# A change to a kernel

A Trainium2 kernel in raw Bass. Each change is traced through the code before it is run; then its result is given, and at the end why.

## The inputs

From the reference program:

~~~python
D_MODEL = 2048
BATCH = 1
SEQ = 256
DEPTH = 1
N_MEM = 256
D_MIX = D_MODEL
GROUP_W = D_MIX // 4
GLA_HEADS = 4
GLA_DV = GROUP_W // GLA_HEADS
GLA_DK = GLA_DV // 2
GLA_QK = GLA_HEADS * GLA_DK
GLA_V = GLA_HEADS * GLA_DV
GLA_RANK = 16
GLA_GATE_NORM = 16.0
GLA_CHUNK = 64
FNET_GROUPS = 4
FNET_CH = GROUP_W // FNET_GROUPS
HY_W = GROUP_W
HY_ORDER = 2
HY_BANDS = 16
HY_EMB = 2 * HY_BANDS + 1
HY_FFN = 64
HY_DECAY_SLOW = -math.log(1e-2) / 1.5
HY_DECAY_FAST = -math.log(1e-2) / 0.3
SC_W = GROUP_W
SHORT_W = 3
IN_SPLITS = (GLA_QK, GLA_QK, GLA_V, GLA_V, 2 * GLA_RANK, GROUP_W, 3 * HY_W, 3 * SC_W)
D_IN = 2 * GLA_QK + 2 * GLA_V + 2 * GLA_RANK + GROUP_W + 3 * HY_W + 3 * SC_W
XA_HEADS = 4
XA_HD = D_MODEL // XA_HEADS
D_FF = ((8 * D_MODEL // 3 + 255) // 256) * 256
EPS = 1e-6
DEPTH_2 = 2
CHUNK = 64
Q_BLOCK = 128
N_A = DEPTH_2 // 2
N_B = DEPTH_2 - N_A
CONV_E = D_MODEL
CONV_WIDTH = 31
DIFF_HEADS = 8
DIFF_HEAD_DIM = 128
DIFF_V = DIFF_HEADS * 2 * DIFF_HEAD_DIM
def setup_inputs(seed=0):
    out = dict(first_inputs(seed))
    for name, value in second_inputs(seed + 1).items():
        if name != "x":
            out[name + "_2"] = value
    return out
def setup_inputs(seed=0):
    import zlib
    import numpy as np
    out = dict(_drawn_inputs(seed))
    spreads = {}
    factors = {'gla_gk_b': 4.565,
     'gla_norm_g': 8.0,
     'hy_ffn_b1': 8.0,
     'hy_ffn_b2': 7.66,
     'hy_sin_freq': 8.0,
     'grp_norm_g': 3.203,
     'mem_norm_g': 8.0,
     'a_norm_g_2': 4.831,
     'a_dw_b_2': 2.892,
     'a_ln_g_2': 6.014,
     'a_ln_b_2': 6.394,
     'kv_norm_g_2': 5.857,
     'k_norm_g_2': 8.0,
     'b_norm_g_2': 6.071,
     'b_q_norm_g_2': 8.0,
     'b_subln_g_2': 8.0}
    for name, (base, spread) in spreads.items():
        noise = np.random.default_rng([zlib.crc32(name.encode()), seed]).standard_normal(out[name].shape)
        drawn = base * np.exp(spread * noise) if base else spread * noise
        out[name] = __import__('jax').numpy.asarray(drawn.astype(out[name].dtype))
    for name, factor in factors.items():
        out[name] = (out[name] * factor).astype(out[name].dtype)
    return out
~~~

## The kernel

This version passes the check below. Parts that the changes do not touch are left out, as marked.

~~~python
import math
import numpy as np
import concourse.bass as bass
from concourse import mybir
F32 = mybir.dt.float32
F32R = mybir.dt.float32r
U32 = mybir.dt.uint32
AF = mybir.ActivationFunctionType
AL = mybir.AluOpType
AX = mybir.AxisListType
P = 128
T = 256
D = 2048
# ... lines 14 to 32 left out
class Signals:
    def __init__(self, nc):
        self.nc, self.sems, self.count, self.at, self.counting = nc, {}, {}, {}, True
# ... lines 36 to 39 left out
    def done(self, kind, *key, by=1):
        self.count[kind] = self.count.get(kind, 0) + by
        if self.counting:
            assert not key or (kind,) + key not in self.at, (kind, key)
            self.at[(kind,) + key] = self.count[kind]
        return self.sem(kind), by
    def landed(self, kind, *key):
        return self.done(kind, *key, by=16)
    def of(self, kind, *key):
        return self.sem(kind), 1 if self.counting else self.at[(kind,) + key]
# ... lines 50 to 61 left out
    def wait_ge(self, sem, value):
        if self.seen.get(sem.name, 0) < value:
            self.seen[sem.name] = value
            self.e.wait_ge(sem, value)
    def matmul(self, o, l, r, start, stop):
        return self.e.matmul(o, l, r, start=start, stop=stop, skip_group_check=True)
# ... lines 68 to 70 left out
        return self.e.activation(o, i, func, scale=scale, **kw)
    def tensor_copy(self, o, i):
        return self.e.tensor_copy(o, i)
    def tensor_tensor(self, o, a, b, op):
        return self.e.tensor_tensor(o, a, b, op)
    def tensor_scalar(self, o, a, s1, op0, s2=None, op1=None):
        if op1 is None:
            return self.e.tensor_scalar(o, a, s1, None, op0)
        return self.e.tensor_scalar(o, a, s1, s2, op0, op1)
# ... lines 80 to 97 left out
        self.signals, self.banks, self.held, self.at = signals, banks, [], {}
# ... lines 99 to 101 left out
        self.at[key] = n % len(self.banks)
        free = self.held[n - len(self.banks)] if n >= len(self.banks) else None
        return self.ap(key), self.signals.of(*free) if free else (self.signals.sem("w_used"), 0)
    def ap(self, key):
        return self.banks[self.at.get(key, 0)]
    def begin(self):
        self.held = []
def kc(ap, c=T):
    return ap.rearrange("p (k c) -> p k c", c=c)
def flat(ap):
    return ap.rearrange("p a c -> p (a c)")
def f(ap):
    return ap.bitcast(F32)
def build_program(nc, I, C, out):
    S = Signals(nc)
    done, landed, of, now = S.done, S.landed, S.of, S.now
    base = (nc.sbuf_base + 31) // 32 * 32
    def at(name, kb, shape, dt=F32):
        return nc.alloc_sbuf_tensor_at(name, [P] + shape, dt, offset=base + int(kb * KB))
    X = at("X", 0, [2, D])
# ... lines 122 to 129 left out
    AR = 122
# ... lines 131 to 137 left out
    HX = at("HX", AR + 50, [2, 2, 512])
# ... lines 139 to 167 left out
    XK, XV = at("XK", AR + 32, [16, T]), at("XV", AR + 48, [2, D])
    XM, QX = at("XM", AR + 64, [2, D]), at("QX", AR + 64, [16, T])
    MEMT = at("MEMT", AR + 48, [16, T])
    NT = at("NT", AR + 80, [2, 512])
# ... lines 172 to 174 left out
    GT, AC = at("GT", AR + 48, [2, 512]), at("AC", AR + 52, [2, 512])
# ... lines 176 to 184 left out
    XD = at("XD", AR + 64, [2, D])
    Dhi, Dlo = at("Dhi", AR + 16, [16, T], F32R), at("Dlo", AR + 32, [16, T], F32R)
    DKT, DV = at("DKT", AR, [16, T]), at("DV", AR + 48, [2, D])
# ... lines 188 to 203 stand in the diff
    banks = [nc.alloc_psum_tensor(f"ps{i}", [P, 512], F32) for i in range(8)]
    pairs = [(banks[0], banks[1]), (banks[2], banks[3])]
    pa, pb = Ring(S, banks[4:6]), Ring(S, banks[6:8])
# ... lines 207 to 214 left out
    def gain(name, k=0):
        g, r = where[name]
        return GC[:, g, r + k:r + k + 1]
# ... lines 218 to 291 left out
        elif name not in TOGETHER.values():
# ... lines 293 to 305 left out
    def full(name):
        return of("w_used", ends[name] - 1)
# ... lines 308 to 312 left out
    def evicted(name):
        by = chunks[number[name]][0]
        return of("evict_" + by, number[name])
# ... lines 316 to 329 left out
    def put(name, j, *steps):
        behind.setdefault((name, j), []).extend(steps)
    def put_each(name, j, steps):
        for n, step in enumerate(steps):
            if step:
                put(name, j + n, step)
# ... lines 336 to 389 left out
    put_each(("mo", 2), 2, [("memT", k) for k in range(0, 12, 2)])
    put_each(("mo", 3), 0, [("memT", 12), ("memT", 14)])
    put(("mo", 3), 2, ("lambda",))
    put(("mo", 3), 6, ("spread",))
    for i in range(4):
# ... lines 395 to 406 stand in the diff
        put_each(n, 4, [("x3T", 4 * i), ("x3T", 4 * i + 2)])
    for i in range(11):
        n = ("down", 0, 0) if i == 5 else ("down", 6, 0) if i == 10 else ("gate", i + 1)
        put(n, -1, ("swap", "ff", i))
        put(n, 5, ("ffT", i))
    for i in range(4):
        n = ("down", 6, i + 1) if i < 3 else ("cb", 0)
        put(n, -1, ("swap", "x4", i))
        put_each(n, 4, [("x4T", 4 * i), ("x4T", 4 * i + 2)])
    put_each(("cb", 0), 2, [("x4scale", 0), ("x4scale", 1), ("x4sq", 0), ("x4sq", 1), ("x4r",)])
# ... lines 417 to 449 left out
    out_put(97, ("zT", 3))
# ... lines 451 to 454 left out
    for i, n, j, *slots in ((0, ("co", 1), 6, (("co", 2), 2), (("co", 2), 3)), (1, ("co", 2), 3, (("co", 2), 7), (("co", 3), 0)),
                            (2, ("co", 3), 0, (("co", 3), 4), (("co", 3), 5)), (3, ("dk", 0), -1, (("dk", 0), 4), (("dk", 0), 5))):
        put(n, j, ("swap", "x5", i))
        for k, slot in zip((4 * i, 4 * i + 2), slots):
            put(*slot, ("x5T", k), *([("x5bT", k)] if i < 3 else []))
# ... lines 460 to 472 stand in the diff
            if what != "ds":
                diff_put(s + lag, (what, n))
        diff_put(s, ("ds", n))
    for h in range(8):
        s = (44, 47, 50, 53, 59, 62, 66, 68)[h]
# ... lines 478 to 492 stand in the diff
            b, free = pa.take(key, freed_by)
            e.wait_ge(*free)
# ... lines 495 to 500 left out
        def turn_pair(stage, k0, event, buf):
            for q in range(2):
                turn((stage, k0 + 2 * q), (event, k0 + 2 * q), lambda t, j: buf[:, t, (2 * q + j) * P:(2 * q + j + 1) * P])
# ... lines 504 to 539 left out
        def gates(d):
# ... lines 541 to 543 left out
            e.wait_ge(*evicted("lr"))
# ... lines 545 to 560 left out
        def states(d):
            order = (0, 1, 2) if d == 0 else (3, 2, 1)
            e.wait_ge(*of("kn", d))
            e.wait_ge(*evicted("v"))
# ... lines 565 to 606 left out
        def fnet1(g):
            b, free = pa.take(("fnet1", g), ("fnet1", g))
            e.wait_ge(*free)
            e.wait_ge(*evicted("fnet"))
# ... lines 611 to 622 left out
                e.matmul(o, buf[:, s * P:(s + 1) * P], CC[:, 0, :], True, False)
                i = e.matmul(o, buf[:, T + s * P:T + (s + 1) * P], CC[:, 1, :], False, True)
            i.then_inc(*done("pb", ("fy", g)))
        def attend(h):
# ... lines 627 to 636 stand in the diff
            b, free = pb.take(("atto", k), ("T_lo", "xo", k))
            e.wait_ge(*free)
            e.wait_ge(*of("att_T", h))
            e.wait_ge(*evicted(("xkv", 7)))
# ... lines 641 to 644 left out
            i.then_inc(*done("pb", ("atto", k)))
# ... lines 646 to 671 left out
        def diff_scores(n):
# ... lines 673 to 676 left out
            e.wait_ge(*of("dqT", 2 * h))
            e.wait_ge(*of("dkT", 2 * h))
# ... lines 679 to 693 left out
        def diff_out(n):
# ... lines 695 to 698 left out
            e.wait_ge(*evicted(("dv", 3)))
# ... lines 700 to 702 left out
        def step(what, *a):
# ... lines 704 to 728 left out
            elif what == "qkT":
                e.wait_ge(*of("d_id", 0))
                e.wait_ge(*evicted("qk"))
# ... lines 732 to 751 left out
                fnet1(k)
            elif what == "fnet2":
                fnet2(k)
# ... lines 755 to 764 stand in the diff
                attend(k)
            elif what == "attT":
                e.wait_ge(*of("att_p", k))
                turn(("attT", k), ("att_T", k), lambda t, mt: EX[:, t * T + mt * P:t * T + (mt + 1) * P])
            elif what == "atto":
                attend_out(*a)
            elif what == "yT":
                e.wait_ge(*evicted(("ca", k)))
                turn_pair("yT", 4 * k, "yT", TB)
            elif what == "zT":
                e.wait_ge(*evicted(("cz", k)))
                turn_pair("zT", 4 * k, "zT", TB)
# ... lines 777 to 786 left out
                stats_part()
            elif what == "stats":
# ... lines 789 to 800 stand in the diff
                diff_turn(k)
            elif what == "do":
# ... lines 803 to 847 left out
        for h, (name, part, _) in enumerate(line):
# ... lines 849 to 861 left out
            else:
                e.wait_ge(*of(*lo_event(h)))
                if k == 0 and c >= 2:
                    e.wait_ge(*evicted(list(number)[c - 2]))
                for j in range(ks):
                    kk = seq[k + j]
                    e.wait_ge(*of("T_lo", stage, (r0 // P if stage == "ff" else 0) + kk // 2 * 2))
# ... lines 869 to 890 left out
    def split_slot(stage, k):
        if (stage, k) == ("mix", 8):
            return 0
        return k if stage != "ff" or k < 24 else k - 24
    def act_program(engine):
        e = Engine(engine)
        def t_hi(stage, k, ring, kind, key):
            b, n = flat(LAID[stage][:, k:k + 2, :]) if stage in LAID else ring.ap(key), split_slot(stage, k)
            hi = EHI if (stage, k) == ("mix", 8) else SPLIT[stage][0]
            e.wait_ge(*(of(f"d_{stage}T{k // 4}", 0) if stage in LAID else of(kind, key)))
            if stage in GAIN:
                e.activation(hi[:, n, :], b[:, 0:T], scale=GAIN[stage](k))
                i = e.activation(hi[:, n + 1, :], b[:, T:2 * T], scale=GAIN[stage](k + 1))
            else:
                i = e.activation(hi[:, n:n + 2, :], kc(b[:, :]))
            i.then_inc(*done("T_hi", stage, k))
# ... lines 907 to 914 stand in the diff
        def evict_copy(name, dst, func=AF.Copy, scale=None):
            ps = psum(name)
            e.wait_ge(*full(name))
            e.activation(dst(0), ps[0], func, scale=scale[:, 0:1])
            e.activation(dst(1), ps[1], func, scale=scale[:, 1:2]).then_inc(*evict(name))
        def evict_squares(name, stage, i):
            ps, ss, c = psum(name), cols(("add", stage), 8), slice(i * 512, (i + 1) * 512)
            e.wait_ge(*of("x_add", stage, i, 0))
            e.activation(ps[0], X[:, 0, c], AF.Square, accum_out=ss[:, i:i + 1])
            e.wait_ge(*of("x_add", stage, i, 1))
            e.activation(ps[1], X[:, 1, c], AF.Square, accum_out=ss[:, 4 + i:5 + i]).then_inc(*evict(name))
        def evict_head_squares(name, i, wait):
            ps, rd = psum(name), cols(("r", "x5"), 2)
            e.wait_ge(*wait)
            e.wait_ge(*full(name))
            e.wait_ge(*of("rstd", "x5"))
            for h in range(2):
                e.activation(ND[:, h, :], ps[h], AF.Square, scale=rd[:, h:h + 1]).then_inc(*done("head_sq", name, h))
        def evict_chunk(name):
# ... lines 934 to 938 left out
            elif kind == "scb":
                evict_copy(name, lambda h: MIX[:, h, 1536:2048], scale=r1)
            elif kind in ("hy0", "hy1", "hy2", "scc"):
                n = ("hy0", "hy1", "hy2", "scc").index(kind)
                e.wait_ge(*(of("short", n - 1, 2) if n else of("window", 1, 1)))
                evict_copy(name, lambda h: U[:, h, :], scale=r1)
            elif kind == "qk":
                e.wait_ge(*of("normed", 3))
                evict_copy(name, lambda h: QK[:, h, :], scale=r1)
            elif kind == "v":
                evict_copy(name, lambda h: VV[:, h, :], scale=r1)
            elif kind == "fnet":
                evict_copy(name, lambda h: FU[:, h, :], scale=r1)
            elif kind == "mo":
                evict_squares(name, "x2", i)
# ... lines 954 to 967 stand in the diff
            elif kind == "gate":
                e.wait_ge(*of("rstd", "x3"))
                if i:
                    e.wait_ge(*evicted(("up", i - 1)))
                evict_copy(name, lambda h: GT[:, h, :], AF.Silu, r3)
            elif kind == "down" and name[1] == 6:
                evict_squares(name, "x4", i)
# ... lines 975 to 979 left out
            elif kind == "cz":
                e.wait_ge(*of("pa", ("zT", 4 * i - 2) if i else ("yT", 14)))
                evict_copy(name, lambda h: TB[:, h, :], AF.Silu, ra)
# ... lines 983 to 995 stand in the diff
            e.wait_ge(*of("pa", ("gates", d)))
            if d:
                e.wait_ge(*of("decay_exp", 0, "dk"))
            for p_ in range(2):
                s = slice(p_ * T, (p_ + 1) * T)
                i = e.activation(BB[:, s], b[:, s], AF.Abs, bias=gain("gkb", 2 * d + p_))
            i.then_inc(*done("gate_abs", d))
            e.wait_ge(*of("gate_abs", d))
            e.activation(BB[:, :], BB[:, :], AF.Exp, scale=-1.0).then_inc(*done("gate_exp", d))
# ... lines 1005 to 1007 left out
        def decay_exps(d):
# ... lines 1009 to 1011 left out
            e.activation(X2[:, :], X1[:, :], AF.Exp, scale=-1 / 16).then_inc(*done("decay_exp", d, "ks"))
            e.wait_ge(*of("decay_exp", d, "ks"))
            e.activation(X1[:, :], X1[:, :], AF.Exp, scale=1 / 16).then_inc(*done("decay_exp", d, "qs"))
            e.wait_ge(*of("decay_arg", d, "kd"))
            e.activation(KD[d][:, :], KD[d][:, :], AF.Exp, scale=1 / 16).then_inc(*done("decay_exp", d, "kd"))
            e.activation(QE[d][:, :], BB[:, :], AF.Exp, scale=1 / 16).then_inc(*done("decay_exp", d, "qe"))
            e.activation(DK[:, d, :, :], BB[:, :].rearrange("p (a n c) -> p a n c", a=2, c=64)[:, :, :, end], AF.Exp, scale=1 / 16) \
                .then_inc(*done("decay_exp", d, "dk"))
# ... lines 1020 to 1029 left out
        def silu_y(q):
            e.wait_ge(*of("normalised", q))
            if q in (3, 4):
                e.wait_ge(*of("zT", 14))
# ... lines 1034 to 1039 left out
        def y_hi(q):
            e.wait_ge(*of("gate_z", 2 * q))
            e.activation(Chi[:, 2 * q:2 * q + 2, :], kc(y_bank(q)[:, :])).then_inc(*done("T_hi", "y", 2 * q))
        def step(what, *a):
# ... lines 1044 to 1067 left out
            elif what == "window":
# ... lines 1069 to 1075 left out
                e.activation(WIN[t][:, :], DEC[:, :], AF.Exp, scale=ALT[:, t, 64:65]).then_inc(*done("window", k, t))
# ... lines 1077 to 1114 left out
            elif what == "mixT":
                if k != 8:
                    e.wait_ge(*full("fnet"))
                e.wait_ge(*of("d_g1", 0))
                t_hi("mix", k, pa, "pa", ("mix", k))
            elif what == "memsq":
                e.wait_ge(*of("d_m", 1))
                for t in range(2):
                    e.activation(XM[:, t, :], MEM[:, t, :], AF.Square, accum_out=cols(("ss", "mem"), 2)[:, t:t + 1]) \
                        .then_inc(*done("mem_sq", t))
# ... lines 1125 to 1137 left out
            elif what == "atto":
                n = 4 * k + 2 * a[1]
                e.wait_ge(*full(("xkv", 7)))
                t_hi("xo", n, pb, "pb", ("atto", n))
            elif what == "x3T":
                e.wait_ge(*full(("xq", 3)))
                moved_hi("x3", k)
            elif what == "ffT":
                e.wait_ge(*full(("xo", 3) if k < 6 else ("down", 0, 3)))
                for q in (0, 2):
                    moved_hi("ff", 4 * k + q)
            elif what == "x4T":
                e.wait_ge(*full(("up", 10)))
# ... lines 1151 to 1156 left out
            elif what == "yT":
                e.wait_ge(*full(("down", 6, 3)))
                for q in (4 * k, 4 * k + 2):
                    e.wait_ge(*of("pa", ("yT", q)))
                    e.activation(YT[:, q:q + 2, PAD:PAD + T], kc(pa.ap(("yT", q))[:, :])).then_inc(*done("yT", q))
            elif what == "zT":
                for q in (4 * k, 4 * k + 2):
                    e.wait_ge(*of("pa", ("zT", q)))
                    e.activation(ZT[:, q:q + 2, 0:T], kc(pa.ap(("zT", q))[:, :])).then_inc(*done("zT", q))
            elif what == "tap0":
                tap0(k)
            elif what == "copy":
                e.wait_ge(*of("tap", 2 * k + 1, CW - 1))
                e.activation(CV[:, 2 * k:2 * k + 2, :], kc(pb.ap(("taps", k))[:, :])).then_inc(*done("copied", k))
            elif what == "provisional":
                e.wait_ge(*of("pa", ("provisional",)))
                e.activation(MU[:, :], pa.ap(("provisional",))[:, 0:T], scale=1.0 / (4 * P)).then_inc(*done("provisional", 0))
# ... lines 1174 to 1179 left out
            elif what == "stats":
# ... lines 1181 to 1183 left out
                e.activation(DIAG[:, 1, :], IDN[:, :], scale=dm[:, 1:2]).then_inc(*done("diag_mean", 0))
            elif what == "spread_rstd":
# ... lines 1186 to 1188 left out
                e.activation(DIAG[:, 3, :], IDN[:, :], scale=rs[:, 1:2]).then_inc(*done("diag_rstd", 0))
# ... lines 1190 to 1193 left out
            elif what == "x5T":
                e.wait_ge(*full(("cz", 3)))
# ... lines 1196 to 1242 left out
    def dve_program(engine):
        e = Engine(engine)
        def t_lo(stage, k, ring, key):
# ... lines 1246 to 1251 left out
            else:
                i = e.tensor_tensor(lo[:, n:n + 2, :], kc(b[:, :]), f(hi[:, n:n + 2, :]), AL.subtract)
            i.then_inc(*done("T_lo", stage, k))
        def moved_lo(stage, k):
            home = "x5" if stage == "x5b" else stage
            (hi, lo), n = SPLIT[stage], split_slot(stage, k)
            e.wait_ge(*of("T_hi", stage, k))
            for j in range(2):
                o, m, h = by_block(lo[:, n + j, :]), moved(home, k + j), by_block(f(hi[:, n + j, :]))
                if stage in GAIN:
                    i = e.stt(o, m, GAIN[stage](k + j), h, AL.mult, AL.subtract)
                else:
                    i = e.tensor_tensor(o, m, h, AL.subtract)
            i.then_inc(*done("T_lo", stage, k))
# ... lines 1266 to 1279 stand in the diff
            ps, c = psum(name), slice(i * 512, (i + 1) * 512)
            e.wait_ge(*full(name))
            for h in range(2):
                e.tensor_tensor(X[:, h, c], ps[h], X[:, h, c], AL.add).then_inc(*done("x_add", stage, i, h))
            if i == 3:
                e.wait_ge(*evicted(name))
                e.reduce(cols(("ss", stage), 2), kc(cols(("add", stage), 8), 4), AL.add).then_inc(*done("x_ss", stage))
        def head_norm(name):
            ps, rd = psum(name), cols(("r", "x5"), 2)
            ss, r = cols(("head_ss", name[1] % 2), 8), cols(("head_r", name[1] % 2), 8)
            for h in range(2):
                e.wait_ge(*of("head_sq", name, h))
                e.reduce(ss[:, 4 * h:4 * h + 4], heads(ND[:, h, :]), AL.add).then_inc(*done("head_sum", name, h))
# ... lines 1293 to 1301 left out
        def evict_chunk(name):
# ... lines 1303 to 1307 left out
            elif kind == "sch":
                e.wait_ge(*of("rstd", "x1"))
                e.wait_ge(*evicted("scc"))
                e.wait_ge(*full(name))
# ... lines 1312 to 1314 left out
            elif kind == "lr":
                e.wait_ge(*of("normed", 3))
                e.wait_ge(*of("rows", 0))
                e.wait_ge(*full(name))
# ... lines 1319 to 1322 left out
            elif kind == "xo":
                e.wait_ge(*of("x_add", "x2", 3, 1))
# ... lines 1325 to 1328 left out
            elif kind == "up":
                e.wait_ge(*of("rstd", "x3"))
                e.wait_ge(*evicted(("gate", i)))
                e.wait_ge(*full(name))
                e.stt(AC[:, 0, :], ps[0], r3[:, 0:1], GT[:, 0, :], AL.mult, AL.mult)
                e.stt(AC[:, 1, :], ps[1], r3[:, 1:2], GT[:, 1, :], AL.mult, AL.mult).then_inc(*evict(name))
            elif kind == "down" and name[1] == 0:
                c = slice(i * 512, (i + 1) * 512)
                e.wait_ge(*of("x_add", "x3", 3, 1))
                e.wait_ge(*full(name))
                e.tensor_tensor(X[:, 0, c], ps[0], X[:, 0, c], AL.add)
                e.tensor_tensor(X[:, 1, c], ps[1], X[:, 1, c], AL.add).then_inc(*evict(name))
            elif kind == "down":
                e.wait_ge(*evicted(("down", 0, 3)))
# ... lines 1343 to 1345 left out
            elif kind == "ca":
                ra = cols(("r", "x4b"), 2)
                e.wait_ge(*of("ra", 0))
                e.wait_ge(*evicted(("cb", i)))
                e.wait_ge(*full(name))
# ... lines 1351 to 1360 left out
            elif kind == "do":
                c = slice(i * 512, (i + 1) * 512)
                e.wait_ge(*of("x_add", "x5", 3, 1))
                e.wait_ge(*full(name))
                e.tensor_tensor(X[:, 0, c], ps[0], X[:, 0, c], AL.add).then_inc(*done("fin", i))
                e.tensor_tensor(X[:, 1, c], ps[1], X[:, 1, c], AL.add).then_inc(*evict(name))
# ... lines 1367 to 1410 left out
        def short(i, s):
            dst = (mixslice(2), HX[:, 0, :, :], HX[:, 1, :, :], mixslice(1))[i]
# ... lines 1413 to 1454 left out
            e.tensor_tensor(mixslice(2)[:, t, :], pb.ap(("back", o, t))[:, :], HX[:, o, t, :], AL.mult).then_inc(*done("back", o, t))
# ... lines 1456 to 1561 left out
        def gate_z(q):
            w = kc(y_bank(q)[:, :])
            e.wait_ge(*of("silu_y", q))
            e.wait_ge(*of("zT", 2 * q))
            e.tensor_tensor(w, w, ZT[:, 2 * q:2 * q + 2, :], AL.mult).then_inc(*done("gate_z", 2 * q))
        def y_lo(q):
            s = slice(2 * q, 2 * q + 2)
            e.wait_ge(*of("T_hi", "y", 2 * q))
            e.tensor_tensor(Clo[:, s, :], kc(y_bank(q)[:, :]), f(Chi[:, s, :]), AL.subtract).then_inc(*done("T_lo", "y", 2 * q))
# ... lines 1571 to 1581 left out
        def step(what, *a):
# ... lines 1583 to 1649 left out
                e.wait_ge(*of("d_g1", 0))
                t_lo("mix", k, pa, ("mix", k))
            elif what == "memT":
# ... lines 1653 to 1663 stand in the diff
                e.reduce(mx, kc(b[:, :]), AL.max).then_inc(*done("att_step"))
                e.wait_ge(*now("att_step"))
                e.tensor_scalar(mx, mx, -XSC, AL.mult).then_inc(*done("att_max", k))
# ... lines 1667 to 1671 left out
            elif what == "attT":
                if k:
                    e.wait_ge(*of("pb", ("atto", 4 * k - 2)))
                e.wait_ge(*of("pa", ("attT", k)))
                e.tensor_copy(PT, pa.ap(("attT", k))[:, :]).then_inc(*done("att_T", k))
            elif what == "atto":
                t_lo("xo", 4 * k + 2 * a[1], pb, ("atto", 4 * k + 2 * a[1]))
# ... lines 1679 to 1686 left out
            elif what == "x4scale":
                e.wait_ge(*of("rstd", "x4"))
                e.wait_ge(*of("swapped", "x4", 3))
                e.wait_ge(*of("d_fg", 0))
                e.stt(X[:, k, :], X[:, k, :], cols(("r", "x4"), 2)[:, k:k + 1], FG[:, :], AL.mult, AL.mult).then_inc(*done("x4_scaled", k))
            elif what == "x4r":
                ra = cols(("r", "x4b"), 2)
                e.wait_ge(*of("rstd", "x4b"))
                e.tensor_tensor(ra, ra, cols(("r", "x4"), 2), AL.mult).then_inc(*done("ra", 0))
# ... lines 1696 to 1709 left out
            elif what == "x5T":
                moved_lo("x5", k)
            elif what == "x5bT":
                moved_lo("x5b", k)
# ... lines 1714 to 1723 stand in the diff
                e.reduce(cols(("dmax", k % 4), 2), pa.ap(("ds", k))[:, 0:2 * nk].rearrange("p (m c) -> p m c", m=2), AL.max, negate=True) \
                    .then_inc(*done("diff_max", k))
            elif what == "dp":
# ... lines 1727 to 1732 left out
            elif what == "gated":
                s = slice(k * T, (k + 1) * T)
                e.wait_ge(*of("diff_o", 2 * k + 1))
                e.wait_ge(*evicted(("dz", k // 2)))
# ... lines 1737 to 1755 left out
    def pool_program(engine):
# ... lines 1757 to 1762 left out
        def load_taps(i, src, c0):
            e.wait_ge(*(of("short", i - 1, 2) if i else of("pb", ("spectrum", 1, 1))))
            e.dma_start(CWB[:, :, :], src[0, :, c0:c0 + 512].partition_broadcast(P)).then_inc(*landed("d_cw", i))
        def shift(i, name):
            e.wait_ge(*evicted(name))
            e.dma_start(UP[1:P, :, :], U[0:P - 1, :, :]).then_inc(*landed("d_u", i, 0))
            e.dma_start(UP[0:1, 1, :], U[P - 1:P, 0, :]).then_inc(*landed("d_u", i, 1))
            e.wait_ge(*of("edge", i))
            e.dma_start(UN[0:P - 1, 0, :], U[1:P, 0, :]).then_inc(*landed("d_u", i, 2))
            e.dma_start(UN[P - 1:P, 0, :], U[0:1, 1, :]).then_inc(*landed("d_u", i, 3))
            e.dma_start(UN[0:P - 1, 1, :], U[1:P, 1, :]).then_inc(*landed("d_u", i, 4))
# ... lines 1774 to 1776 left out
        def evict_chunk(name):
# ... lines 1778 to 1785 left out
            elif kind == "qk":
                e.wait_ge(*of("normed", 3))
                e.dma_start(RST[:, :], C["reset"]).then_inc(*landed("d_gk", "reset"))
                e.memset(GKW[0:32, :, :], 0.0).then_inc(*done("gk_zero", 0))
                e.wait_ge(*of("gk_zero", 0))
                e.dma_start(GKW[0:16, 0, :], I["gla_gk_w"][0, 0]).then_inc(*landed("d_gk", 1))
                e.dma_start(GKW[16:32, 1, :], I["gla_gk_w"][0, 1]).then_inc(*landed("d_gk", 2))
            elif kind == "mo" and i == 3:
                add_rstd("x2")
            elif kind == "xo" and i == 3:
                add_rstd("x3")
                e.wait_ge(*full(name))
                e.dma_start(FG[:, :], I["final_norm_g"].partition_broadcast(P)).then_inc(*landed("d_fg", 0))
# ... lines 1799 to 1802 left out
            elif kind in ("dk", "dq"):
                if name == ("dk", 0):
                    e.wait_ge(*full(("co", 3)))
                    e.dma_start(MROW, C["mask_row"]).then_inc(*landed("d_mrow", 0))
# ... lines 1807 to 1819 left out
        def step(what, *a):
            k = a[0] if a else None
            if what == "x1sq" and k == 1:
# ... lines 1823 to 1829 stand in the diff
            elif what == "ED" and a == (0, 0):
                e.wait_ge(*of("ED", 0, 0))
                e.dma_start(TMP[0:1, 0:512], I["hy_skip"][0, 1:2, :]).then_inc(*landed("d_sk", 1))
            elif what == "tables":
                e.wait_ge(*of("spectrum", 1, 1))
                for n, (o, c) in enumerate(((IDF, "idf"), (FC, "fc"), (CC, "cc"))):
                    e.dma_start(o[:, :, :], C[c]).then_inc(*landed("d_t", n))
# ... lines 1837 to 1842 left out
            elif what == "mem":
                e.wait_ge(*of("T_lo", "mix", 6))
                e.wait_ge(*of("T_lo", "mix", 2))
                for t in range(2):
                    e.dma_start(MEM[:, t, :], I["mem"][0, t * P:(t + 1) * P, :]).then_inc(*landed("d_m", t))
                e.dma_start(LP[0:1, :, :], I["b_lambda_2"]).then_inc(*landed("d_lp", 0))
                for q in range(4):
                    e.dma_start(MEMT[:, 4 * q:4 * q + 4, :], C["memT"][:, 4 * q:4 * q + 4, :]).then_inc(*landed(f"d_memT{q}", 0))
            elif what == "memsq":
                e.wait_ge(*of("mem_sq", 1))
# ... lines 1853 to 1880 left out
        e.dma_start(GC[:, 1:NGRP, :], C["gains"][:, 1:NGRP, :]).then_inc(*landed("d_g1", 0))
        e.dma_start(W1[0:33, :], I["hy_ffn_w1"][0]).then_inc(*landed("d_f", 0))
        e.dma_start(W2[0:64, :], I["hy_ffn_w2"][0]).then_inc(*landed("d_f", 1))
        e.dma_start(FT[0:33, :], C["feats"]).then_inc(*landed("d_f", 2))
        e.wait_ge(*of("w_used", 4))
        e.dma_start(W3[0:64, :], I["hy_ffn_w3"][0]).then_inc(*landed("d_hw3", 0))
        e.dma_start(DEC[:, :], I["hy_decay"].flatten()[0:1024].partition_broadcast(P)).then_inc(*landed("d_dec", 0))
        e.dma_start(TMP[0:1, 0:512], I["hy_skip"][0, 0:1, :]).then_inc(*landed("d_sk", 0))
        e.dma_start(IDN[:, :], C["ident"]).then_inc(*landed("d_id", 0))
        e.dma_start(MSK[:, 0:128], C["masks"]).then_inc(*landed("d_msk", 0))
        e.wait_ge(*of("w_used", 6))
        e.dma_start(FD[:, :, :], C["fd"]).then_inc(*landed("d_fd", 0))
        e.dma_start(ALT[:, :, :], C["alt"]).then_inc(*landed("d_fd", 1))
        e.dma_start(FH[:, :, :, :], C["fh"]).then_inc(*landed("d_fd", 2))
# ... lines 1895 to 1908 left out
    def sp_program(engine):
        e = Engine(engine)
        def load_piece(n):
            src, per, w = pieces[n]
            e.dma_start(kc(RAW[:, n % 4, 0:per * w], w), src).then_inc(*landed(f"d_w{n % 4}", n))
        def load_xT(q):
            e.dma_start(XT[:, 4 * q:4 * q + 4, :], C["xT"][:, 4 * q:4 * q + 4, :]).then_inc(*landed(f"d_x1T{q}", 0))
        e.dma_start(GC[:, 0, :], C["gains"][:, 0, :]).then_inc(*landed("d_g0", 0))
        load_xT(0)
        src, per, w = pieces[0]
        e.dma_start(kc(RAW[:, 0, 0:1024], w), src[:, 0:2, :]).then_inc(*landed("d_w_first", 0))
        e.dma_start(kc(RAW[:, 0, 1024:2048], w), src[:, 2:4, :]).then_inc(*landed("d_w0", 0))
# ... lines 1921 to 1923 left out
        begun = 0
        for h, (name, part, _) in enumerate(line):
# ... lines 1926 to 1932 stand in the diff
                    e.wait_ge(*of(*lo_event(begun)))
                    if n in (8, 9):
                        t = n - 8
                        e.dma_start(X[:, t, :], I["x"][0, t * P:(t + 1) * P, :]).then_inc(*landed(f"d_x{t}", 0))
                    load_piece(n)
# ... lines 1938 to 1944 stand in the diff
                e.wait_ge(*(of("fin", i) if t == 0 else evicted(("do", i))))
                e.dma_start(out[0, t * P:(t + 1) * P, s], X[:, t, s]).then_inc(*landed("d_out", i, t))
# ... lines 1947 to 1999 left out
def laid_out(inputs):
    def turned(a):
# ... lines 2002 to 2031 left out
~~~

## The check

Each version is built for the chip and then run in the instruction-level simulator with its race detector on. The run must end, and the outputs must be finite and agree with the reference within bounds. A version can fail by a data race, a semaphore race, a deadlock, NaN or inf, wrong values, a read of memory that it has not written, or a refusal by the build. The simulator fills memory that was never written with NaN and refuses most reads of bytes that still belong to an earlier tile. The race detector takes semaphore waits and drains, with what follows from them, as order. Queue order serves between TensorE's matmuls and transposes, except in the row-tile case below; on another engine it does not order a compute instruction's write after an earlier compute instruction's read, whatever the distance. It also counts as data races, when nothing orders them, two engines on one PSUM bank and 32-partition quadrant, reads included; two matmuls from different row tiles of one tiling mode into one bank and quadrant; and two Pool instructions in which different Q7 cores both read or both write the same 16 partitions, the cores being counted from each operand's start partition. A wait on an engine's compute instruction covers its earlier compute instructions. Most reads of SBUF or PSUM bytes last written under another tensor's name are refused, padding included.

## Change 1, to the kernel above

~~~diff
--- before.py
+++ after.py
@@ -188,16 +188,31 @@
     ND = at("ND", AR + 80, [2, 512])
     DQT, DZ = at("DQT", 16, [16, T]), at("DZ", 32, [2, D])
     Ohi, Olo = at("Ohi", AR, [16, T], F32R), at("Olo", 16, [16, T], F32R)
-    SWAP = {"x2": (at("T2", AR + 64, [1024]), at("B2", AR + 68, [1024])),
+    SWAP = {"xk": (at("TK", AR + 72, [1024]), None), "xq": (at("TQ", AR + 12, [1024]), at("BQ", AR + 8, [1024])),
+             "dk": (at("TDK", AR + 64, [1024]), at("BDK", AR + 68, [1024])),
+             "dq": (at("TDQ", 32, [1024]), at("BDQ", 36, [1024])),
+             "x2": (at("T2", AR + 64, [1024]), at("B2", AR + 68, [1024])),
              "x3": (at("T3", AR + 64, [1024]), at("B3", AR + 68, [1024])),
              "x4": (at("T4", AR + 80, [1024]), at("B4", AR + 48, [1024])),
              "x5": (at("T5", AR + 80, [1024]), at("B5", AR + 54, [1024])),
              "ff": (at("TF", AR + 80, [1024]), flat(AC))}
-    SWAPS = [("x2", i) for i in range(4)] + [("x3", i) for i in range(4)] + [("ff", i) for i in range(11)] + [("x4", i) for i in range(4)] + [("x5", i) for i in range(4)]
+    SWAPS = [("x2", 0), ("x2", 1), ("xk", 0), ("x2", 2), ("xk", 1), ("x2", 3), ("xk", 2), ("xk", 3)]
+    SWAPS += [("xq", i) for i in range(3)] + [("x3", i) for i in range(4)] + [("ff", i) for i in range(11)] + [("x4", i) for i in range(4)] + [("x5", i) for i in range(4)]
+    SWAPS += [("dk", i) for i in range(4)] + [("dq", i) for i in range(4)]
     def turned_blocks(stage, t):
         return SWAP[stage][0][:, :].rearrange("p (q t k c) -> p q t k c", q=4, t=2, k=4)[:, :, t]
+    def blocks_home(stage, i):
+        if stage == "xk":
+            return flat(XK[:, 4 * i:4 * i + 4, :])
+        return SWAP[stage][1][:, :]
+    def landing(stage, i):
+        return [of(move_kind(stage, i, b), stage, i, 3) for b in range(4)]
+    def move_kind(stage, i, b):
+        return f"d_move{b}" + ("s" if b > 1 and by_sync_alone(stage, i) else "")
+    def by_sync_alone(stage, i):
+        return stage == "dq" and i > 0
     def moved(stage, k):
-        return SWAP[stage][1][:, :].rearrange("p (b k c) -> p k b c", b=8, k=4)[:, k % 4]
+        return blocks_home(stage, k // 4).rearrange("p (b k c) -> p k b c", b=8, k=4)[:, k % 4]
     def by_block(ap):
         return ap.rearrange("p (b c) -> p b c", b=8)
     MROW, MASK = TMP[0:1, 768:1024], at("MASK", 121, [256], F32R)[0:1, :]
@@ -395,12 +410,15 @@
         put(("xkv", i), -1, ("swap", "x2", i))
         put_each(("xkv", i), 4, [("x2T", 4 * i), ("x2T", 4 * i + 2)])
     for i in range(4):
-        put(("xkv", i + 1), 0, ("xkT", i))
-    for h in range(4):
-        n = ("xq", h + 1) if h < 3 else ("xo", 0)
-        put(n, 0, ("qxT", h))
-        for s, j in (("att", 1), ("attT", 3 if h < 3 else 2), (("atto", 0), 5 if h < 3 else 3), (("atto", 1), 6 if h < 3 else 4)):
-            put(n, j, (s, h) if isinstance(s, str) else (s[0], h, s[1]))
+        put(("xkv", i + 1), 3, ("swap", "xk", i))
+    for h in range(3):
+        n, m = ("xq", h + 1), ("xq", h + 2) if h < 2 else ("xo", 0)
+        put(n, -1, ("swap", "xq", h))
+        put(n, 4, ("qxT", h), ("att", h))
+        put(n, 6, ("attT", h))
+        put_each(m, 0, [("atto", h, 0), ("atto", h, 1)])
+    put(("xo", 0), 0, ("qxT", 3))
+    put_each(("xo", 0), 1, [("att", 3), ("attT", 3), ("atto", 3, 0), ("atto", 3, 1)])
     for i in range(4):
         n = ("xo", i + 1) if i < 3 else ("gate", 0)
         put(n, -1, ("swap", "x3", i))
@@ -460,13 +478,16 @@
     put_each(("dk", 0), 6, [("x5bT", 12), ("x5bT", 14)])
     put(("dk", 2), 0, ("mask",))
     for i in range(4):
-        put(("dk", i + 1) if i < 3 else ("dv", 0), 3, ("dkT", i))
+        n = ("dk", i + 1) if i < 3 else ("dv", 0)
+        put(n, -1, ("swap", "dk", i))
+        put(n, 4, ("dkT", i))
     diff_slots = [(("dq", i), j) for i in range(4) for j in range(8)] + [(("dz", i), j) for i in range(4) for j in range(8)]
     diff_slots += [(("do", 0), j) for j in range(8)]
     def diff_put(slot, *steps):
         put(*diff_slots[slot], *steps)
     for i in range(4):
-        diff_put((11, 20, 26, 35)[i], ("dqT", i))
+        put(("dq", i + 1) if i < 3 else ("dz", 0), -1, ("swap", "dq", i))
+        diff_put((11, 22, 31, 38)[i], ("dqT", i))
     for n in range(16):
         s = 12 + 3 * n
         for lag, what in ((7, "dscale"), (6, "dsquare"), (5, "do"), (4, "dcopy"), (3, "dt"), (2, "dp"), (1, "dexp"), (0, "ds")):
@@ -478,15 +499,15 @@
         diff_put(s - 1, ("gated", h))
         diff_put(s, ("oT", h))
     def move(e, stage, i, blocks):
-        turned, home = SWAP[stage]
+        turned, home = SWAP[stage][0], blocks_home(stage, i)
         e.wait_ge(*of("swapped", stage, i))
-        if i and stage != "ff":
+        if i and stage in ("x2", "x3", "x4", "x5"):
             e.wait_ge(*of("T_lo", "x5b" if stage == "x5" else stage, 4 * i - 2))
         for b in blocks:
             for q in range(4):
                 to = home[32 * q:32 * q + 32, :].rearrange("p (t b n) -> p b t n", t=2, b=4)[:, b]
                 e.dma_start(to, turned[32 * b:32 * b + 32, q * T:(q + 1) * T].rearrange("p (t n) -> p t n", t=2)) \
-                    .then_inc(*landed(f"d_move{b}", stage, i, q))
+                    .then_inc(*landed(move_kind(stage, i, b), stage, i, q))
     def pe_program(engine):
         e = Engine(engine)
         def turn(key, freed_by, src):
@@ -627,10 +648,12 @@
             b, free = pa.take(("att", h), ("att_exp", h))
             e.wait_ge(*free)
             e.wait_ge(*of("qxT", 4 * h + 2))
-            e.wait_ge(*of("xkT", 14))
+            for landed_blocks in landing("xk", h):
+                e.wait_ge(*landed_blocks)
             for t in range(2):
                 for j in range(4):
-                    i = e.matmul(b[:, t * T:(t + 1) * T], QX[:, 4 * h + j, t * P:(t + 1) * P], XK[:, 4 * h + j, :], j == 0, j == 3)
+                    k = 4 * h + j
+                    i = e.matmul(b[:, t * T:(t + 1) * T], QX[:, k, t * P:(t + 1) * P], moved("xk", k), j == 0, j == 3)
             i.then_inc(*done("pa", ("att", h)))
         def attend_out(h, q):
             k = 4 * h + 2 * q
@@ -755,10 +778,7 @@
             elif what == "mixT":
                 e.wait_ge(*(of("gla_o", 1) if k < 4 else of("normed", k // 4)))
                 turn_nat("mix", k, MIX)
-            elif what == "xkT":
-                e.wait_ge(*evicted(("xkv", k)))
-                turn_pair("xkT", 4 * k, "xkT", NT)
-            elif what == "qxT":
+            elif what == "qxT" and k == 3:
                 e.wait_ge(*evicted(("xq", k)))
                 turn_pair("qxT", 4 * k, "qxT", NT)
             elif what == "att":
@@ -789,12 +809,6 @@
                 stats()
             elif what == "statsT":
                 stats_spread()
-            elif what == "dkT":
-                e.wait_ge(*evicted(("dk", k)))
-                turn_pair("dkT", 4 * k, "dkT", ND)
-            elif what == "dqT":
-                e.wait_ge(*evicted(("dq", k)))
-                turn_pair("dqT", 4 * k, "dqT", ND)
             elif what == "ds":
                 diff_scores(k)
             elif what == "dt":
@@ -907,8 +921,8 @@
         def moved_hi(stage, k):
             home = "x5" if stage == "x5b" else stage
             hi, n = SPLIT[stage][0], split_slot(stage, k)
-            for b in range(4):
-                e.wait_ge(*of(f"d_move{b}", home, k // 4, 3))
+            for landed_blocks in landing(home, k // 4):
+                e.wait_ge(*landed_blocks)
             for j in range(2):
                 i = e.activation(by_block(hi[:, n + j, :]), moved(home, k + j), scale=GAIN[stage](k + j) if stage in GAIN else 1.0)
             i.then_inc(*done("T_hi", stage, k))
@@ -954,14 +968,14 @@
             elif kind == "xkv" and i < 4:
                 e.wait_ge(*of("rstd", "mem"))
                 if i:
-                    e.wait_ge(*of("pa", ("xkT", 4 * i - 2)))
+                    e.wait_ge(*of("swapped", "xk", i - 1))
                 evict_copy(name, lambda h: NT[:, h, :], scale=rm)
             elif kind == "xkv":
                 e.wait_ge(*of("T_lo", "mem", 14))
                 evict_copy(name, lambda h: XV[:, h, (i - 4) * 512:(i - 3) * 512], scale=rm)
             elif kind == "xq":
                 e.wait_ge(*of("rstd", "x2"))
-                e.wait_ge(*of("pa", ("qxT", 4 * i - 2) if i else ("xkT", 14)))
+                e.wait_ge(*(of("swapped", "xq", i - 1) if i else of("swapped", "xk", 3)))
                 evict_copy(name, lambda h: NT[:, h, :], scale=r2)
             elif kind == "xo":
                 evict_squares(name, "x3", i)
@@ -983,13 +997,13 @@
             elif kind == "co":
                 evict_squares(name, "x5", i)
             elif kind == "dk":
-                evict_head_squares(name, i, of("pa", ("dkT", 4 * i - 2)) if i else full(("co", 3)))
+                evict_head_squares(name, i, of("swapped", "dk", i - 1) if i else full(("co", 3)))
             elif kind == "dv":
                 evict_copy(name, lambda h: DV[:, h, i * 512:(i + 1) * 512], scale=rd)
             elif kind == "dq":
-                evict_head_squares(name, i, of("pa", ("dqT", 4 * i - 2) if i else ("dkT", 14)))
+                evict_head_squares(name, i, of("swapped", "dq", i - 1) if i else of("swapped", "dk", 3))
             elif kind == "dz":
-                e.wait_ge(*full(("dv", 3)))
+                e.wait_ge(*of("dqT", 14))
                 evict_copy(name, lambda h: DZ[:, h, i * 512:(i + 1) * 512], AF.Silu, rd)
         def gate_logs(d):
             b = pa.ap(("gates", d))
@@ -1266,14 +1280,16 @@
         def swap(stage, i):
             n = SWAPS.index((stage, i))
             if n:
-                for b in range(4):
-                    e.wait_ge(*of(f"d_move{b}", *SWAPS[n - 1], 3))
-            home_free = {("x2", 0): of("mem_sq", 1), ("x3", 0): of("pa", ("att", 3)), ("x5", 0): of("pa", ("zT", 14)), ("ff", 0): of("pa", ("qxT", 14))}
+                for landed_blocks in landing(*SWAPS[n - 1]):
+                    e.wait_ge(*landed_blocks)
+            home_free = {("xq", 0): full(("xkv", 7)), ("dk", 0): full(("co", 3)), ("dq", 0): full(("dv", 3)),
+                         ("x2", 0): of("mem_sq", 1), ("x3", 0): of("pa", ("att", 3)), ("x5", 0): of("pa", ("zT", 14)), ("ff", 0): of("pa", ("qxT", 14))}
             if i == 0 and (stage, i) in home_free:
                 e.wait_ge(*home_free[stage, i])
-            e.wait_ge(*(evicted(("up", i)) if stage == "ff" else of("x_add", stage, i, 1)))
+            made = {"ff": "up", "xk": "xkv", "xq": "xq", "dk": "dk", "dq": "dq"}
+            e.wait_ge(*(evicted((made[stage], i)) if stage in made else of("x_add", stage, i, 1)))
             for t in range(2):
-                a = AC[:, t, :] if stage == "ff" else X[:, t, i * 512:(i + 1) * 512]
+                a = {"ff": AC, "xk": NT, "xq": NT, "dk": ND, "dq": ND}[stage][:, t, :] if stage in made else X[:, t, i * 512:(i + 1) * 512]
                 m = e.turn_blocks(turned_blocks(stage, t), a.rearrange("p (k q c) -> p q k c", k=4, q=4))
             m.then_inc(*done("swapped", stage, i))
         def add_x(name, stage, i):
@@ -1653,11 +1669,17 @@
                 t_lo("mem", k, pa, ("mem", k))
             elif what == "x2T":
                 moved_lo("x2", k)
-            elif what in ("xkT", "qxT"):
-                e.wait_ge(*of("mem_sq", 1))
+            elif what == "qxT":
+                if k < 3:
+                    for landed_blocks in landing("xq", k):
+                        e.wait_ge(*landed_blocks)
                 for q in (4 * k, 4 * k + 2):
-                    e.wait_ge(*of("pa", (what, q)))
-                    e.tensor_copy((XK if what == "xkT" else QX)[:, q:q + 2, :], kc(pa.ap((what, q))[:, :])).then_inc(*done(what, q))
+                    if k < 3:
+                        e.tensor_copy(by_block(QX[:, q, :]), moved("xq", q))
+                        e.tensor_copy(by_block(QX[:, q + 1, :]), moved("xq", q + 1)).then_inc(*done("qxT", q))
+                    else:
+                        e.wait_ge(*of("pa", ("qxT", q)))
+                        e.tensor_copy(QX[:, q:q + 2, :], kc(pa.ap(("qxT", q))[:, :])).then_inc(*done("qxT", q))
             elif what == "att":
                 b, mx, sm = pa.ap(("att", k)), cols(("att_max", k), 2), cols(("att_sum", k), 2)
                 e.wait_ge(*of("pa", ("att", k)))
@@ -1714,10 +1736,12 @@
             elif what in ("dkT", "dqT"):
                 dst, g, scale = (DKT, "kn", 1.0) if what == "dkT" else (DQT, "qn", 128 ** -0.5)
                 e.wait_ge(*full(("co", 3) if what == "dkT" else ("dv", 3)))
+                for landed_blocks in landing(what[:2], k):
+                    e.wait_ge(*landed_blocks)
                 for q in (4 * k, 4 * k + 2):
-                    e.wait_ge(*of("pa", (what, q)))
-                    e.tensor_scalar(dst[:, q:q + 2, :], kc(pa.ap((what, q))[:, :]), gain(g), AL.mult, scale, AL.mult) \
-                        .then_inc(*done(what, q))
+                    for n in (q, q + 1):
+                        i = e.tensor_scalar(by_block(dst[:, n, :]), moved(what[:2], n), gain(g), AL.mult, scale, AL.mult)
+                    i.then_inc(*done(what, q))
             elif what == "dexp":
                 nk = P * (k % 2 + 1)
                 e.wait_ge(*of("pa", ("ds", k)))
@@ -1823,7 +1847,8 @@
                 e.wait_ge(*of("x1_sq", 1))
                 rstd("x1", cols(("ss", "x1"), 2), 2, D, cols(("r", "x1"), 2))
             elif what == "swap":
-                move(e, *a, blocks=(2, 3))
+                if not by_sync_alone(*a):
+                    move(e, *a, blocks=(2, 3))
             elif what == "window" and a == (0, 1):
                 e.wait_ge(*of("window", 0, 1))
                 e.dma_start(DEC[:, :], I["hy_decay"].flatten()[1024:2048].partition_broadcast(P)).then_inc(*landed("d_dec", 1))
@@ -1926,7 +1951,7 @@
             if part == 0:
                 for what, *a in behind.get((name, -1), ()):
                     if what == "swap":
-                        move(e, *a, blocks=(0, 1))
+                        move(e, *a, blocks=(0, 1, 2, 3) if by_sync_alone(*a) else (0, 1))
             while begun <= ahead(h):
                 n = halves[begun][0] + 4
                 if piece_end(n - 4) == begun and n < len(pieces):
@@ -1938,7 +1963,7 @@
                 begun += 1
             for what, *a in behind.get((name, part), ()):
                 if what == "swap":
-                    move(e, *a, blocks=(0, 1))
+                    move(e, *a, blocks=(0, 1, 2, 3) if by_sync_alone(*a) else (0, 1))
         for i in range(4):
             s = slice(i * 512, (i + 1) * 512)
             for t in range(2):
~~~

### Trace

**Step 1. The hunks in order.**
- Tables: new 4 KiB areas TK (AR+72), TQ/BQ (AR+12, AR+8), TDK/BDK (AR+64, AR+68), TDQ/BDQ (32, 36). SWAPS gains xk, xq, dk, dq. `blocks_home`, `landing` and `move_kind` are new.
- Slots: xkT becomes swap xk. Heads 0 to 2 of qx use swap xq and head 3 stays on PE. dk and dq get swaps, and the dqT slots shift.
- `move`: home by stage, T_lo wait only for x2 to x5, kinds `d_move2s` and `d_move3s`.
- PE: `attend` reads `moved("xk", k)` and waits on landings. The xkT, dkT, dqT and first three qxT turns go.
- ACT: landing waits in `moved_hi`. NT and ND evictions wait on `swapped`, and dz waits on dqT 14.
- DVE: `swap` gets new sources and guards. qxT, dkT and dqT read moved blocks.
- Pool and SP: dq 1 to 3 move wholly on SP.

**Step 2. Does the issue order of swaps equal SWAPS?** `swap` waits for `landing(*SWAPS[n - 1])`, so a mismatch would deadlock.
- xkv0,-1: x2 0. xkv1,-1: x2 1. xkv1,3: xk 0. xkv2,-1: x2 2. xkv2,3: xk 1. xkv3,-1: x2 3. xkv3,3: xk 2. xkv4,3: xk 3.
- This is the list, item by item. Then xq 0, 1, 2 come at xq1, xq2 and xq3, and x3 starts at xo1.
- x5 3 sits at dk0,-1, dk 0 to 3 at dk1, dk2, dk3 and dv0, and dq 0 to 3 at dq1, dq2, dq3 and dz0. The order agrees.

**Step 3. Can a wait on `d_move` be met by other increments?** Each move makes four DMAs of 16 per block kind, and `landing` asks for key 3, the full count. The next swap waits for all four kinds before `swapped`, and `move` waits for `swapped`. So two moves never share a semaphore in flight. Pool raises d_move2/3 through dq 0, and SP raises the separate `s` kinds for dq 1 to 3. `landing("dq", 0)` names the Pool kinds and `landing("dq", 1)` the new ones. PE's late wait for xk h is a smaller value on a count whose increments are all ordered.

**Step 4. Is the block order right?** Home index is t·512 + b·128 + k·32 + c. `moved` splits it as (b8 k c), so the column for chunk k is token t·128 + b·32 + c, natural order over 256. XK's quarter is 4·256 = 1024 floats, the size that rearrange needs. Chunk 4h+j lies in quarter h, the one `attend(h)` waits for. The moving operand is now 8 runs of 32 fp32 against a flat 256-column output. Element counts agree, 256 and 256. The Trainium skill's matmul limit of 512 moving columns holds. Whether the builder insists on equal shapes is not printed.

**Step 5. TK over XM and QX.** XM is AR+64 to 80, and TK is its 72 to 76. ACT's squares end at mem_sq 1, which DVE waits for in x2 0. QX chunks 8 to 11 later overwrite TK. The last DMA read, xk 3, is landed before swap xq 0, earlier on DVE. Chunks 0 to 3 cover T2, whose x2 3 move landed before xk 2. Chunks 4 to 7 cover B2, read by `moved_lo` on DVE. Queue order alone would not cover that write, but PE waited on those T_lo before xq 0, and swap xq waits `evicted(("xq", 0))`, which follows the matmuls.

**Step 6. XK written by DMA.** The former DVE write came after mem_sq and the turn of evicted xkv 0. The DMA comes after `swapped xk 0`, which covers earlier DVE work and `evicted(("xkv", 0))`. The earlier tenants of AR+32 are not printed. Reads use the name XK, as do the DMA writes.

**Step 7. BQ and TQ.** The guard is `full(("xkv", 7))`. If xo's split shares AR+0 to 16, then chunks 8 to 11 fall on BQ and 12 to 15 on TQ. The SPLIT line is left out, but this worst case can be tested. T_hi xo 8 waits for pb atto 8, which waits for att_T 2, and DVE raises that after reading BQ in qxT 2. TQ's last DMA read is landed before qxT 2. Head 3 has no swap. Move xq 1 rewrites BQ after swapped xq 1 (xq2,-1), later than qxT 0 (xq1,4) on DVE, so the DVE signal covers the read.

**Step 8. NT.** ACT overwrites NT for xkv i after swapped xk i-1. xq 0 waits for xk 3, and xq 3 for xq 2. PE turns xq 3 after its eviction. TF, at the same bytes, waits for pa qxT 14, which PE still produces.

**Step 9. Attention slots and rings.** At xq1,4 DVE does qxT 0 then att 0, and PE's att 0 waits qxT 2, written there. On xo0 the slots are 0: atto 2,0 and qxT 3; 1: atto 2,1 and att 3; 2: attT 3; 3 and 4: atto 3. DVE's attT 3 waits for pb atto 10, issued by PE at slot 1. The pa turn qxT 12 waits on att_exp 2, from before. No circle appears. EX's guard is left out.

**Step 10. The dk path.** Swap dk i reads ND after `evicted`, and ACT refills ND after swapped dk i-1. TDK/BDK lie in XD, guarded by full co 3. dkT i reads BDK at slot 4, before swap dk i+1 at the next -1. Any XD writer in the diff phase that follows ds also follows dqT 0, which on DVE is after dkT 3.

**Step 11. The dq path.** Swaps come just before slots 8, 16, 24 and 32, with dqT at 11, 22, 31 and 38. Each read precedes the next swap. Scores for head 2 (n=4) are at 24, head 4 at 36 and head 6 at 48, after 22, 31 and 38. TDQ/BDQ are the first 8 KiB of DZ. `e.wait_ge(*of("dqT", 14))` holds ACT's first dz write until BDQ has been read and TDQ's DMAs have landed. dqT 3 is at dz0 slot 6, and needs only dq 3's SP moves, so it does not wait on dz's eviction.

**Step 12. Can SP stall a move?** Mid-chunk moves such as xk 0 follow SP's loop over `ahead(h)` at slot 3. DVE needs that landing at xkv2,-1, five slots later. The body of `ahead` is not shown. Moves at -1 are issued before that loop.

**Step 13. Operands.** The DVE copies pair 8×32 views on both sides in SBUF fp32. `gain(g)` is a [P,1] scalar. The removed mem_sq wait stays covered by swap x2 0.

**Step 14. Weighing.** No fault closes on the printed lines. The riskiest access is the dz eviction over BDQ, closed by the dqT 14 wait. Next is the order of XK's DMA writes and its read as a strided matmul operand, closed by `landing("xk", h)`. What remains includes unseen tenants of AR+8 to 16 and AR+64 to 72. The forecast is a pass.

Verdict before the run: it passes the check (chance of passing: 77 in 100).

### Result

The version passed the check. It also gave the right result on a Trainium2 chip.

## Why change 1 passed

A near version was refused by the build:

~~~text
AssertionError: matmul: the stationary operand (lhsT) lowers to [[4096, 128], [128, 4], [1, 32]], which must be a [K, M] pattern with exactly one free dimension (got 3 dims including the partition dim); slice or rearrange lhsT so its free dims merge (the compiler back end: "RHS AP can only have one free dimension")
  line 897, in pe_program: step(*s)
  line 784, in step: attend(k)
  line 655, in attend: i = e.matmul(b[:, t * T:(t + 1) * T], q, moved("xk", k), j == 0, j == 3)
  line 67, in matmul: return self.e.matmul(o, l, r, start=start, stop=stop, skip_group_check=True)
~~~

From that version to this one (the hunks that bear on the fault; 7 others are left out):

~~~diff
--- before.py
+++ after.py
@@ -189,5 +189,5 @@
     DQT, DZ = at("DQT", 16, [16, T]), at("DZ", 32, [2, D])
     Ohi, Olo = at("Ohi", AR, [16, T], F32R), at("Olo", 16, [16, T], F32R)
-    SWAP = {"xk": (at("TK", AR + 72, [1024]), None), "xq": (at("TQ", AR + 12, [1024]), None),
+    SWAP = {"xk": (at("TK", AR + 72, [1024]), None), "xq": (at("TQ", AR + 12, [1024]), at("BQ", AR + 8, [1024])),
              "dk": (at("TDK", AR + 64, [1024]), at("BDK", AR + 68, [1024])),
              "dq": (at("TDQ", 32, [1024]), at("BDQ", 36, [1024])),
@@ -203,9 +203,13 @@
         return SWAP[stage][0][:, :].rearrange("p (q t k c) -> p q t k c", q=4, t=2, k=4)[:, :, t]
     def blocks_home(stage, i):
-        if stage in ("xk", "xq"):
-            return flat((XK if stage == "xk" else QX)[:, 4 * i:4 * i + 4, :])
+        if stage == "xk":
+            return flat(XK[:, 4 * i:4 * i + 4, :])
         return SWAP[stage][1][:, :]
     def landing(stage, i):
-        return [of(f"d_move{b}", stage, i, 3) for b in range(4)]
+        return [of(move_kind(stage, i, b), stage, i, 3) for b in range(4)]
+    def move_kind(stage, i, b):
+        return f"d_move{b}" + ("s" if b > 1 and by_sync_alone(stage, i) else "")
+    def by_sync_alone(stage, i):
+        return stage == "dq" and i > 0
     def moved(stage, k):
         return blocks_home(stage, k // 4).rearrange("p (b k c) -> p k b c", b=8, k=4)[:, k % 4]
@@ -411,5 +415,5 @@
         n, m = ("xq", h + 1), ("xq", h + 2) if h < 2 else ("xo", 0)
         put(n, -1, ("swap", "xq", h))
-        put(n, 4, ("att", h))
+        put(n, 4, ("qxT", h), ("att", h))
         put(n, 6, ("attT", h))
         put_each(m, 0, [("atto", h, 0), ("atto", h, 1)])
@@ -646,12 +648,11 @@
             b, free = pa.take(("att", h), ("att_exp", h))
             e.wait_ge(*free)
-            for moves in (landing("xk", h), landing("xq", h) if h < 3 else [of("qxT", 14)]):
-                for landed_blocks in moves:
-                    e.wait_ge(*landed_blocks)
+            e.wait_ge(*of("qxT", 4 * h + 2))
+            for landed_blocks in landing("xk", h):
+                e.wait_ge(*landed_blocks)
             for t in range(2):
                 for j in range(4):
                     k = 4 * h + j
-                    q = moved("xq", k)[:, 4 * t:4 * t + 4] if h < 3 else QX[:, k, t * P:(t + 1) * P]
-                    i = e.matmul(b[:, t * T:(t + 1) * T], q, moved("xk", k), j == 0, j == 3)
+                    i = e.matmul(b[:, t * T:(t + 1) * T], QX[:, k, t * P:(t + 1) * P], moved("xk", k), j == 0, j == 3)
             i.then_inc(*done("pa", ("att", h)))
         def attend_out(h, q):
@@ -778,5 +779,5 @@
                 e.wait_ge(*(of("gla_o", 1) if k < 4 else of("normed", k // 4)))
                 turn_nat("mix", k, MIX)
-            elif what == "qxT":
+            elif what == "qxT" and k == 3:
                 e.wait_ge(*evicted(("xq", k)))
                 turn_pair("qxT", 4 * k, "qxT", NT)
@@ -1670,7 +1671,14 @@
                 moved_lo("x2", k)
             elif what == "qxT":
-                for q in (12, 14):
-                    e.wait_ge(*of("pa", ("qxT", q)))
-                    e.tensor_copy(QX[:, q:q + 2, :], kc(pa.ap(("qxT", q))[:, :])).then_inc(*done("qxT", q))
+                if k < 3:
+                    for landed_blocks in landing("xq", k):
+                        e.wait_ge(*landed_blocks)
+                for q in (4 * k, 4 * k + 2):
+                    if k < 3:
+                        e.tensor_copy(by_block(QX[:, q, :]), moved("xq", q))
+                        e.tensor_copy(by_block(QX[:, q + 1, :]), moved("xq", q + 1)).then_inc(*done("qxT", q))
+                    else:
+                        e.wait_ge(*of("pa", ("qxT", q)))
+                        e.tensor_copy(QX[:, q:q + 2, :], kc(pa.ap(("qxT", q))[:, :])).then_inc(*done("qxT", q))
             elif what == "att":
                 b, mx, sm = pa.ap(("att", k)), cols(("att_max", k), 2), cols(("att_sum", k), 2)
~~~

The easiest place to break was `attend(h)`, where both matmul operands could have been taken straight from block-ordered memory. In the near version the stationary operand was `moved("xq", k)[:, 4 * t:4 * t + 4]`. It lowers to `[[4096, 128], [128, 4], [1, 32]]`: four runs of 32, stepped by 128, so the two free dims cannot merge. The rule comes from the message: the stationary operand must be a [K, M] pattern with exactly one free dimension.

The passing version reads `QX[:, k, t * P:(t + 1) * P]`, 128 adjacent elements. The blocks land in BQ, and DVE unscrambles them with `e.tensor_copy(by_block(QX[:, q, :]), moved("xq", q))`. PE waits on `of("qxT", 4 * h + 2)`. Only the moving operand keeps the block form, `moved("xk", k)`, 8 runs of 32, and this run shows that it is accepted.

The other risk is reuse of bytes. The moves rewrite BQ only after `swapped` of the next xq, which DVE raises after its qxT copies. BDQ and TDQ lie under DZ, and `e.wait_ge(*of("dqT", 14))` holds the first dz write back.

The trace in hindsight. The outcome was right, but the shape rule was not reached: Step 4 looked only at the moving operand, and no step checked that the stationary one has a single free dimension. Steps 2, 3, 5, 7, 8 and 11 did the work on order and reuse.

Step 11 is false in "needs only dq 3's SP moves": `dqT` also waits on `full(("dv", 3))`, which is already past by then, and on DVE's earlier queued steps.

The result settles the open shape question of Step 4. It also settles, for this program, the unseen tenants in Steps 6, 7 and 10, EX's guard in Step 9 and `ahead` in Step 12. Those parts rested on left-out lines. Step 10's claim about any XD writer was a guess.

To carry over. When a change feeds a matmul from block-ordered or rearranged memory, lower each operand by hand: outside `perf_mode=DoubleRow`, the stationary one must merge to a single free dimension, even where the moving one may keep two.
